# A change to a kernel

A Trainium2 kernel in raw Bass. Each change is traced through the code before it is run; then its result is given, and at the end why.

## The inputs

From the reference program:

~~~python
D_MODEL = 2048
BATCH = 1
SEQ = 512
DEPTH = 1
GRID_W = 64
CTX_LEN = 256
D_MIX = D_MODEL
D_FOURIER = D_MIX // 2
N_FOURIER_GROUPS = 4
FOURIER_GROUP = D_FOURIER // N_FOURIER_GROUPS
D_LRU = D_MIX - D_FOURIER
N_LRU_HEADS = 8
LRU_HEAD = D_LRU // N_LRU_HEADS
LRU_CONV = 4
LRU_C = 8.0
D_FF = 5632
FFN_CONV = 3
N_MOD = 6
EPS = 1e-6
POS_BASE = 10000.0
kernel_name = "hybrid_fourier_rglru_dit_block"
_drawn_inputs = setup_inputs
def setup_inputs(seed: int = 0) -> dict:
    key = jax.random.key(seed)
    ks = jax.random.split(key, 32)
    f32 = jnp.float32
    nrm = lambda k, shape, s: jax.random.normal(k, shape, f32) * s
    u = jax.random.uniform(ks[16], (DEPTH, 2, D_LRU), f32, 0.9, 0.999)
    a_base = u ** (1.0 / LRU_C)
    lam = jnp.log(a_base) - jnp.log1p(-a_base)
    return {
        "x": nrm(ks[0], (BATCH, SEQ, D_MODEL), 1.0),
        "c": nrm(ks[1], (BATCH, D_MODEL), 1.0),
        "ctx": nrm(ks[2], (BATCH, CTX_LEN, D_MODEL), 1.0),
        "c_ctx": nrm(ks[3], (D_MODEL,), 1.0),
        "w_ada": nrm(ks[4], (DEPTH, D_MODEL, N_MOD * D_MODEL), 0.5 * D_MODEL ** -0.5),
        "b_ada": nrm(ks[5], (DEPTH, N_MOD * D_MODEL), 0.01),
        "g_mix_pre": 1.0 + nrm(ks[6], (DEPTH, D_MODEL), 0.02),
        "g_mix_post": 1.0 + nrm(ks[7], (DEPTH, D_MODEL), 0.02),
        "g_ffn_pre": 1.0 + nrm(ks[8], (DEPTH, D_MODEL), 0.02),
        "g_ffn_post": 1.0 + nrm(ks[9], (DEPTH, D_MODEL), 0.02),
        "w_in": nrm(ks[10], (DEPTH, D_MODEL, D_FOURIER + 2 * D_LRU), D_MODEL ** -0.5),
        "conv_lru_w": nrm(ks[11], (DEPTH, LRU_CONV, D_LRU), LRU_CONV ** -0.5),
        "conv_lru_b": nrm(ks[12], (DEPTH, D_LRU), 0.01),
        "w_rec_gate": nrm(ks[13], (DEPTH, 2, N_LRU_HEADS, LRU_HEAD, LRU_HEAD), LRU_HEAD ** -0.5),
        "b_rec_gate": nrm(ks[14], (DEPTH, 2, D_LRU), 0.01),
        "w_in_gate": nrm(ks[15], (DEPTH, 2, N_LRU_HEADS, LRU_HEAD, LRU_HEAD), LRU_HEAD ** -0.5),
        "b_in_gate": nrm(ks[17], (DEPTH, 2, D_LRU), 0.01),
        "lru_lambda": lam,
        "w_fourier": nrm(ks[18], (DEPTH, N_FOURIER_GROUPS, FOURIER_GROUP, FOURIER_GROUP), FOURIER_GROUP ** -0.5),
        "b_fourier": nrm(ks[19], (DEPTH, D_FOURIER), 0.01),
        "w_out": nrm(ks[20], (DEPTH, D_MIX, D_MODEL), D_MIX ** -0.5),
        "w_up": nrm(ks[21], (DEPTH, D_MODEL, 2 * D_FF), D_MODEL ** -0.5),
        "conv_ffn_w": nrm(ks[22], (DEPTH, FFN_CONV, 2 * D_FF), FFN_CONV ** -0.5),
        "conv_ffn_b": nrm(ks[23], (DEPTH, 2 * D_FF), 0.01),
        "w_down": nrm(ks[24], (DEPTH, D_FF, D_MODEL), D_FF ** -0.5),
    }
def setup_inputs(seed=0):
    import zlib
    import numpy as np
    out = dict(_drawn_inputs(seed))
    spreads = {}
    factors = {'ctx': 5.817,
     'b_ada': 4.136,
     'g_mix_pre': 7.998,
     'g_mix_post': 8.0,
     'g_ffn_pre': 24.392,
     'g_ffn_post': 31.977,
     'conv_lru_b': 8.0,
     'b_rec_gate': 64.0,
     'b_in_gate': 64.0,
     'b_fourier': 64.0,
     'conv_ffn_b': 49.079}
    for name, (base, spread) in spreads.items():
        noise = np.random.default_rng([zlib.crc32(name.encode()), seed]).standard_normal(out[name].shape)
        drawn = base * np.exp(spread * noise) if base else spread * noise
        out[name] = __import__('jax').numpy.asarray(drawn.astype(out[name].dtype))
    for name, factor in factors.items():
        out[name] = (out[name] * factor).astype(out[name].dtype)
    return out
~~~

## The kernel

This version passes the check below. Parts that the changes do not touch are left out, as marked.

~~~python
from contextlib import ExitStack
import numpy as np
import concourse.bass as bass
from concourse import mybir
F32 = mybir.dt.float32
F32R = mybir.dt.float32r
ALU = mybir.AluOpType
ACT = mybir.ActivationFunctionType
ds = bass.ds
P = 128
D = 2048
KT = D // P
L = 512
# ... lines 14 to 31 left out
OUT_H = {}
for _m in range(4):
    OUT_H[_m] = (UF[-1] + 2 + _m, UF[-1] + 6 + _m)
for _m in range(4, KT):
    OUT_H[_m] = (UF[-1] + 10 + 2 * (_m - 4), UF[-1] + 11 + 2 * (_m - 4))
FIRST = 3
UP, DOWN = {}, {}
_n = OUT_H[KT - 1][1] + 1
FFN0 = _n
# ... lines 41 to 53 left out
H = L // 2
# ... lines 55 to 66 left out
LAST = [(_m, 0, L) for _m in range(4)] + [(_m, 0, H) for _m in range(4, KT)] + [(_m, H, L) for _m in range(4, KT)]
SPLIT = KT
DOWN_TILE = {DOWN[_c] + _u: KT * _c + 2 * _u + 2 for _c in range(NCH) for _u in range(KT // 2)}
COUNT = {}
for _n in range(UNITS):
    COUNT[_n] = _n + 1 - sum(_d <= _n for _d in DOWN_TILE)
AFTER_OUT = {0: (), 1: (), 2: (OUT_H[4][1],), 3: OUT_H[5]}
# ... lines 74 to 80 stand in the diff
ASLOTS = 3
ACOL = 1024
COLS = (0, 1, 2, 4, 3, 6, 7)
STRIPS = 5
EARLY = 8
STRIPS_AT = {OUT_H[4][1]: (0, 1)}
for _i in range(2, EARLY):
    STRIPS_AT[OUT_H[_i + 5][0]] = (_i,)
FFN_ADA = 5
ADA_RING = []
for _q in range(len(COLS) * KT):
# ... lines 92 to 98 stand in the diff
ADA_FREE = (0, 1, 2, 0, 3, 5, 6)
SUM_AFTER = {7: 2, 11: 3}
TAKE_AT = {8: 2, 12: 3}
ADA_OUT = (0, 0, 1, 2, 3, 3, 3, 4, 4, 4, 4, 3, 3, 3, 2, 0)
# ... lines 103 to 107 left out
for _name, _n in (("ones", P), ("ident", P), ("pick", 4), ("quarters", 4), ("cond", 2 * KT), ("b_ada", 6 * KT), ("g_mix_pre", KT), ("g_mix_post", KT),
# ... lines 109 to 120 left out
class Chain:
    def __init__(self, eng, sem):
        self.eng, self.sem, self.k = eng, sem, 0
    def step(self, ins):
        ins.then_inc(self.sem, 1)
# ... lines 126 to 128 left out
def build(nc, x1_d, x_t, ctx_t, par_d, late_d, stream, ada0, adabg, gates_d, tabs_d, wf_d, out_t):
    ctx = ExitStack()
    with ctx:
        def sem(name):
            return ctx.enter_context(nc.semaphore(name))
# ... lines 134 to 141 left out
        mod_x = sbuf(ctx, "mod_x", [P, 6 * KT])
# ... lines 143 to 148 left out
        late_raw, h_hi = twice(ctx, "late_raw", "h_hi", [P, KT, L])
        x0, h_lo = twice(ctx, "x0", "h_lo", [P, KT, L])
# ... lines 151 to 158 left out
        def tile(t, k, a=0, b=L):
            return t[:, ds(k * L + a, b - a)]
        ones, ident, pick, quarters = pcol("ones"), pcol("ident"), pcol("pick"), pcol("quarters")
        gain_x, gain_c, gain_y, gain_f, gain_d = (gain[:, KT * i:KT * i + KT] for i in range(5))
# ... lines 163 to 209 left out
        with ExitStack() as s:
            x1 = sbuf(s, "x1", [P, KT, L])
        t_raw, t_lo = twice(fin, "t_raw", "t_lo", [P, 4, 3 * H])
        t_hi = sbuf(fin, "t_hi", [P, 4, 3 * H], F32R)
# ... lines 214 to 216 left out
        acc = sbuf(fin, "acc", [P, KT * L])
        with ExitStack() as s:
            late_par = sbuf(s, "late_par", [P, NLATE])
            sq1 = sbuf(s, "sq1", [P, 2, L])
            ss1 = sbuf(s, "ss1", [P, L])
            ss_z = sbuf(s, "ss_z", [P, L])
# ... lines 223 to 240 left out
        def hi_unit(n):
# ... lines 242 to 244 left out
            return h_hi[:, 2 * i:2 * i + 2, :].rearrange("p k l -> p (k l)")
        def lo_unit(n):
# ... lines 247 to 249 left out
            return h_lo[:, 2 * i:2 * i + 2, :].rearrange("p k l -> p (k l)")
        def sums_of(n):
            if WSUM[n]:
                return sums1_raw[:, :], sums1_hi[:, :], sums1_lo[:, :]
# ... lines 254 to 259 stand in the diff
            return ada_raw0[:, :] if s == 0 else ada_raw12[:, s - 1, :]
        def sq_home(k):
            if k % 6 < 2:
                return sq0[:, k % 6, :]
            home = ada_raw0 if k % 6 < 4 else ada_acc0
# ... lines 265 to 267 left out
        def strip_raw(i):
            if i < EARLY:
                return acc[:, ds((12 + 2 * (i % 2)) * L, 2 * L)]
# ... lines 271 to 275 left out
        bank = [ctx.enter_context(nc.psum_tensor(f"bank{i}", [P, 512], F32)) for i in range(8)]
# ... lines 277 to 292 left out
        x_posed, sq_done, sq_added = sem("x_posed"), sem("sq_done"), sem("sq_added")
# ... lines 294 to 298 left out
        xz_added, diag_made, spread = sem("xz_added"), sem("diag_made"), sem("spread")
# ... lines 300 to 318 left out
        yc_rounded, yc_ready, y_copied = sem("yc_rounded"), sem("yc_ready"), sem("y_copied")
        h2_pre, h2_rounded, h2_ready = (sem(n) for n in ("h2_pre", "h2_rounded", "h2_ready"))
# ... lines 321 to 345 left out
        OUT_BANK = (0, 1, 3, 4)
# ... lines 347 to 349 left out
        def _(sp):
            def load_unit(n):
                if n >= UNITS - KEPT:
                    sp.wait_ge(*used(DOWN[NCH - 1] - 1))
                elif BEFORE[n] >= 0:
                    sp.wait_ge(*used(BEFORE[n]))
                sp.dma_start(raw_unit(n), stream[n]).then_inc(raw_sem(n)[0], 16)
            def load_a0(u):
                if u >= A0SLOTS:
                    sp.wait_ge(a0_used, u - A0SLOTS + 1)
                sp.dma_start(ada0_raw[:, u % A0SLOTS, :], ada0[u]).then_inc(a0_in[u % A0SLOTS], 16)
            sp.dma_start(x0[:, 0:4, :], x_t[:, 0:4, :]).then_inc(x_in[0], 16)
            sp.dma_start(pos0[:, :], late_d[:, NCONV:NLATE]).then_inc(pos_in, 16)
            sp.dma_start(par[:, :], par_d).then_inc(par_in, 16)
            for i in range(1, 4):
                sp.dma_start(x0[:, 4 * i:4 * i + 4, :], x_t[:, 4 * i:4 * i + 4, :]).then_inc(x_in[i], 16)
            for i in range(2):
                sp.dma_start(c0[:, 8 * i:8 * i + 8, :], ctx_t[:, 8 * i:8 * i + 8, :]).then_inc(c_in[i], 16)
# ... lines 368 to 373 left out
            for h in range(HEADS):
                if h > 0:
                    sp.wait_ge(gates_done, 2 * h)
                sp.dma_start(g_raw[:, :], gates_d[h]).then_inc(gate_in, 16)
                for n in range(SLOT0 + 4 * h + 4, SLOT0 + 4 * h + 8):
                    load_unit(n)
            def load_strip(i):
                if i > 1:
                    sp.wait_ge(strip_used, i - 1)
                sp.dma_start(strip_raw(i), adabg[STRIPS * KT + i]).then_inc(strip_in[i % 2], 16)
            def load_late_strips():
                sp.wait_ge(*used(OUT_H[KT - 1][1]))
                for i, half_of in enumerate((x0, late_raw)):
                    at = STRIPS * KT + EARLY + 4 * i
                    sp.dma_start(half_of[:, KT // 2:KT, :].rearrange("p (i k) l -> p i (k l)", k=2),
                                 adabg[at:at + 4].rearrange("i p c -> p i c")).then_inc(strip_late[i], 16)
            for n in range(SLOT0 + 4 * HEADS + 4, UNITS):
                load_unit(n)
                if n in STRIPS_AT:
                    if n == OUT_H[4][1]:
                        sp.wait_ge(yc_ready, KT)
                    for i in STRIPS_AT[n]:
                        load_strip(i)
                if n == FFN0 + 3:
# ... lines 398 to 404 stand in the diff
                sp.dma_start(half_of[:, KT // 2:KT, :], x1_d[:, 8 * i:8 * i + 8, :]).then_inc(x1_in_again, 16)
            for i in range(2 * KT):
                k, at = i % KT, i // KT * H
                if i < KT:
                    sp.wait_ge(out_pool, i + 1)
                else:
                    sp.wait_ge(out_ready, i - KT + 1)
                sp.dma_start(out_t[:, k, at:at + H], x1_back(k)[:, at:at + H]).then_inc(stored, 16)
            sp.wait_ge(stored, 16 * 2 * KT)
        @block.gpsimd
        def _(pool):
# ... lines 416 to 445 left out
            for i in range(4):
                pool.dma_start(x1[:, 4 * i:4 * i + 4, :], x_t[:, 4 * i:4 * i + 4, :]).then_inc(x1_in[i], 16)
# ... lines 448 to 450 left out
            for k in range(KT):
                pool.wait_ge(tail_scaled, k + 1)
                x = x1_back(k)[:, 0:H]
                nc.gpsimd.tensor_tensor(x, x, tile(acc, k, 0, H), ALU.add).then_inc(out_pool, 1)
        @block.scalar
        def _(act):
# ... lines 457 to 468 left out
            def square(dst, src, n, fewer=0):
                if n > 1:
                    act.wait_ge(sq_added, n - 1 + fewer)
                a.activation(dst, src, ACT.Square).then_inc(sq_done, 1)
            def std(b, rms):
                a.activation(rms, b[:, 0:rms.shape[-1]], ACT.Sqrt, bias=eps[:, :], scale=1.0 / D).then_inc(std_done, 1)
# ... lines 475 to 481 left out
            for k in range(KT):
                act.wait_ge(x_posed, k // 4 + 1)
                if k >= 12:
                    act.wait_ge(sq_added, 8 + 2 * ((k - 12) // 2))
                elif k >= 6:
                    act.wait_ge(sq_added, k - 5)
                a.activation(sq_home(k), x0[:, k, :], ACT.Square).then_inc(sq_done, 1)
            def square_c(k):
# ... lines 490 to 493 left out
                elif k > 1:
                    act.wait_ge(sq_added, KT - 2)
# ... lines 496 to 498 left out
            act.wait_ge(sq_added, KT)
# ... lines 500 to 510 left out
            def round_h(c):
                for k in range(2 * c, 2 * c + 2):
                    act.wait_ge(h_pre, 2 * k + 1)
                    a.activation(h_hi[:, k, :], x0[:, k, :], ACT.Identity, bias=mod_x[:, k:k + 1]).then_inc(h_rounded, 1)
                    act.wait_ge(h_pre, 2 * k + 2)
                    a.activation(hc_hi[:, k, :], c0[:, k, :], ACT.Identity, bias=mod_c[:, k:k + 1]).then_inc(h_rounded, 1)
# ... lines 517 to 527 left out
            def seeds(h):
                taps, bias = pcol("lru_conv_w", h * 4 + 2, 1), pcol("lru_conv_b", h, 1)
# ... lines 530 to 533 left out
                a.activation(xc[:, h % 2, C:C + L], bx[:, :], ACT.Identity, bias=bias, scale=taps).then_inc(xc_seed, 1)
                a.activation(xc[:, h % 2, 0:C], bc[:, 0:C], ACT.Identity, bias=bias, scale=taps).then_inc(xc_seed, 1)
            def sigmoids(h, d):
# ... lines 537 to 543 left out
                a.activation(lru_i[:, d, 0:C], bank[7][:, C:2 * C], ACT.Sigmoid, bias=bi).then_inc(gates_read, 1)
# ... lines 545 to 620 left out
            def round_yc(n):
# ... lines 622 to 624 left out
                a.activation(h_hi[:, n, :], src, ACT.Copy).then_inc(yc_rounded, 1)
# ... lines 626 to 678 left out
            def out_tile(m):
                act.wait_ge(*used(OUT_H[m][1]))
                b = bank[OUT_BANK[m % 4]]
                if m == KT - 1:
                    a.activation(tile(acc, m), b[:, :], ACT.Copy).then_inc(y_copied, 1)
                square(sq1[:, 0, :], b[:, :], KT + 2 * m)
                if m > 0:
                    act.wait_ge(sq_added, KT + 2 * m)
                a.activation(sq1[:, 1, :], b[:, :], ACT.Square, scale=gain_y[:, m:m + 1]).then_inc(sq_done, 1)
                if m < KT - 1:
                    a.activation(tile(acc, m), b[:, :], ACT.Copy).then_inc(y_copied, 1)
            act.wait_ge(yc_ready, KT)
            act.wait_ge(z_scale, 1)
            for m in range(KT):
                out_tile(m)
                hi(*AFTER_OUT[m])
            act.wait_ge(sums_y, 1)
            a.activation(tot[:, 4:8], bank[7][:, 0:4], ACT.Sqrt, bias=eps[:, :], scale=1.0 / D).then_inc(std_done, 1)
            act.wait_ge(x1_total, 1)
            a.activation(tot[:, 12:16], tot[:, 8:12], ACT.Sqrt, bias=eps[:, :], scale=1.0 / D).then_inc(std_done, 1)
# ... lines 699 to 706 stand in the diff
                    a.activation(ada_acc1[:, 0:2 * P], bank[2][:, 0:2 * P], ACT.Copy).then_inc(strip_copied, 1)
            def seed(src, dst, at, done):
                a.activation(dst, src, ACT.Identity, bias=lcol(late_par, "ffn_conv_b", at, 1),
                             scale=lcol(late_par, "ffn_conv_w", at * 3 + 1, 1)).then_inc(done, 1)
# ... lines 711 to 720 left out
            def seeds_of(n):
                if n > 1:
                    act.wait_ge(ffn_split, n - 1)
                if n < CH:
                    b = UP_BANK(n)
                    gate, value = bank[b[0]][:, :], bank[b[1]][:, :]
                    act.wait_ge(*used(FFN0 + 3 * FIRST + n if n < FIRST else UP[0, n] + 3))
# ... lines 728 to 739 left out
            for n in range(FIRST):
                u = FFN0 + 3 * FIRST + n
# ... lines 742 to 750 left out
            a.activation(first_of_two(h_hi[:, KT // 2:KT, :]), first_of_two(acc[:, KT // 2 * L:KT * L].rearrange("p (k l) -> p k l", l=L)),
# ... lines 752 to 755 left out
            def copy_first(n):
                act.wait_ge(*used(UP[n // CH, n % CH] + 2))
                act.wait_ge(conv_v, n)
                a.activation(up_sum[:, 0:H], bank[UP_BANK(n)[2]][:, 0:H], ACT.Copy).then_inc(first_copied, 1)
# ... lines 760 to 776 left out
            def tail_root(half):
                act.wait_ge(totals, half + 1)
                a.activation(tot[:, 2 * half:2 * half + 2], bank[4 + half][:, 0:2], ACT.Sqrt, bias=eps[:, :], scale=1.0 / D).then_inc(std_done, 1)
# ... lines 780 to 794 left out
        def _(pe):
# ... lines 796 to 803 left out
            for k in range(6):
                pe.wait_ge(sq_done, k + 1)
                t.matmul(bank[0][:, :], ones, sq_home(k), start=k == 0, stop=False).then_inc(sq_added, 1)
            for i in range(5):
                pe.wait_ge(sq_paired, i + 1)
                t.matmul(bank[0][:, :], ones, sq_home(7 + 2 * i), start=False, stop=i == 4).then_inc(sq_added, 2)
# ... lines 810 to 826 left out
            def add_c(k):
                pe.wait_ge(csq_done, k + 1)
                t.matmul(bank[1][:, 0:C], ones, csq_home(k), start=k == 0, stop=k == KT - 1).then_inc(csq_added, 1)
# ... lines 830 to 882 left out
            def half(out, n, which):
                pe.wait_ge(lo_done, n + 1)
                for j in range(8):
                    k = 8 * which + j
                    mm = three(out, *block_of(n, j), h_hi[:, k, :], h_lo[:, k, :], k == 0, k == KT - 1)
                mm.then_inc(unit_used, 1)
# ... lines 889 to 1013 left out
            def out_rest(*ks):
                for k in ks:
                    pe.wait_ge(yc_ready, k + 1)
                for m in range(4):
                    n = OUT_H[m][1]
                    pe.wait_ge(lo_done, n + 1)
                    for k in ks:
                        mm = three(bank[OUT_BANK[m]][:, :], *block_of(n, k - 8), h_hi[:, k, :], h_lo[:, k, :], False, k == KT - 1)
# ... lines 1022 to 1061 left out
                    mm = t.matmul(bank[2][32 * q:32 * q + 1, 0:256], csil[:, 2 * i:2 * i + 1], strip_raw(i)[:, 256 * q:256 * q + 256],
                                  start=i == 0, stop=i == KT - 1, tile_position=(0, 32 * q))
                mm.then_inc(strip_used, 1)
            def turn_strips():
                pe.wait_ge(strip_copied, 1)
# ... lines 1067 to 1092 stand in the diff
            token_sums(sq1[:, 1, :], bank[1], False, True).then_inc(sums_z, 1)
            pe.wait_ge(xz_added, KT)
            token_sums(ss_xz, bank[6], True, True).then_inc(sums_xz, 1)
# ... lines 1096 to 1103 stand in the diff
                    k = 4 * kg + j
                    pe.wait_ge(h2_ready, k + 1)
                    for pair in pairs:
                        b = UP_BANK(pair)
                        for i in range(2):
                            mm = three(bank[b[i]][:, :], *block_of(FFN0 + FIRST * kg + pair, 4 * i + j), h_hi[:, k, :], h_lo[:, k, :],
# ... lines 1110 to 1125 left out
            def four_tiles(n, kg, b, first, last):
                pe.wait_ge(lo_done, n + 1)
                for j in range(4):
                    k = 4 * kg + j
                    for i in range(2):
                        mm = three(bank[b[i]][:, :], *block_of(n, 4 * i + j), h_hi[:, k, :], h_lo[:, k, :], k == first, k == last)
                mm.then_inc(unit_used, 1)
            def seven_products(n, w, b):
# ... lines 1134 to 1141 left out
                for ab in range(2):
                    q = 2 * w + ab
                    k = KT // 2 + 2 * q
                    b11, b21 = ((h_hi[:, i, 0:H], h_lo[:, i, 0:H]) for i in (k, k + 1))
                    b22 = h_hi[:, k + 1, H:L], h_lo[:, k + 1, H:L]
                    t4 = t_hi[:, q, 2 * H:3 * H], t_lo[:, q, 2 * H:3 * H]
                    product(common[:, 0:H], block_of(n, ab), b11, q == 0, False)
# ... lines 1149 to 1191 left out
            for i, kg in enumerate((2, 3, 0, 1)):
# ... lines 1193 to 1199 left out
            def last_down(i, ks):
                m, a0, a1 = LAST[i]
                for k in ks:
                    mm = three(bank[m % 4][:, 0:a1 - a0], *block_of(DOWN[c] + m // 2, CH * (m % 2) + k), act_hi[:, k, a0:a1],
                               act_lo[:, k, a0:a1], k == 0, k == CH - 1)
                if k == CH - 1:
                    mm.then_inc(down_done, 1)
            def tail_totals(half):
                pe.wait_ge(sq_added, 3 * KT - 2 + (len(LAST) if half else SPLIT))
                for j in range(2):
                    at = half * H + P * j
# ... lines 1211 to 1217 stand in the diff
            for i in range(4):
                pe.wait_ge(lo_done, DOWN[c] + i // 2 + 1)
                last_down(i, range(CH - 1))
            pe.wait_ge(ffn_split, FT)
# ... lines 1222 to 1235 left out
        def _(dve):
            chain = Chain(dve, dve_chain)
            v = nc.vector
            def lo(*units):
                for n in units:
                    dve.wait_ge(hi_done, n + 1)
                    if n in WSUM:
                        v.tensor_tensor(lo_unit(n), raw_unit(n), hi_unit(n).bitcast(F32), ALU.subtract)
                        raw, high, low = sums_of(n)
                        v.tensor_tensor(low, raw, high.bitcast(F32), ALU.subtract).then_inc(lo_done, 1)
                    else:
                        v.tensor_tensor(lo_unit(n), raw_unit(n), hi_unit(n).bitcast(F32), ALU.subtract).then_inc(lo_done, 1)
            def add_square(ss, sq, n, first=False, fewer=0):
                dve.wait_ge(sq_done, n + 1)
                if first:
                    v.tensor_copy(ss, sq).then_inc(sq_added, 1)
                else:
                    dve.wait_ge(sq_added, n + fewer)
                    v.tensor_tensor(ss, ss, sq, ALU.add).then_inc(sq_added, 1)
# ... lines 1255 to 1259 left out
            def eat_ada(blocks):
                nonlocal eaten
                for _i in range(blocks):
# ... lines 1263 to 1266 left out
                    dst, scale = ada_acc(n), csil[:, 2 * k:2 * k + 1]
                    if k == 0:
                        if ADA_FREE[n]:
                            dve.wait_ge(ada_summed, ADA_FREE[n])
                        v.tensor_scalar(dst, ada_raw(s), scale, None, ALU.mult).then_inc(ada_eaten, 1)
                    else:
                        dve.wait_ge(ada_eaten, q)
                        v.scalar_tensor_tensor(dst, ada_raw(s), scale, dst, ALU.mult, ALU.add).then_inc(ada_eaten, 1)
                    eaten += 1
            def take_ada(n, b, col=0):
                dve.wait_ge(ada_summed, n + 1)
                at = 2 * KT + 8 * COLS[n]
                v.tensor_tensor(mod_x[:, at:at + 8], b[:, col:col + 8], pcol("b_ada", at, 8), ALU.add).then_inc(ada_read, 1)
# ... lines 1280 to 1298 left out
            def modulate(c):
# ... lines 1300 to 1309 left out
                for k in range(2 * c, 2 * c + 3):
# ... lines 1311 to 1315 left out
                    if k > 2 * c:
# ... lines 1317 to 1320 left out
                        v.scalar_tensor_tensor(hc_lo[:, j, :], c0[:, j, :], mod_c[:, j:j + 1], hc_hi[:, j, :].bitcast(F32),
                                               ALU.add, ALU.subtract).then_inc(h_ready, 1)
# ... lines 1323 to 1346 left out
            def convolve(h):
                bx, bc = ux_bank(h)
                dve.wait_ge(xc_seed, 2 * h + 2)
                for tap, off in ((0, -2), (1, -1), (3, 1)):
                    w = pcol("lru_conv_w", h * 4 + tap, 1)
                    for b, at, n in ((bx, C, L), (bc, 0, C)):
                        first, last = max(0, -off), min(n, n - off)
                        dst = xc[:, h % 2, at + first:at + last]
                        if tap:
                            chain.wait()
                        ins = v.scalar_tensor_tensor(dst, b[:, first + off:last + off], w, dst, ALU.mult, ALU.add)
                        if tap == 3 and at == 0:
                            ins.then_inc(xc_done, 1)
# ... lines 1360 to 1373 left out
            def finish_head(h):
                for d in range(2):
# ... lines 1376 to 1379 left out
                    if d == 0:
                        ins = v.tensor_tensor_scan(lru_u[:, d, :], lru_r[:, d, :], lru_i[:, d, :], 0.0, ALU.mult, ALU.add)
                    else:
# ... lines 1383 to 1386 left out
                        ins = v.tensor_tensor_scan(o, a, b, lru_u[:, d, 0:1], ALU.mult, ALU.add)
                    ins.then_inc(scan_done, 1)
# ... lines 1389 to 1393 left out
            def split_chan():
                dve.wait_ge(chan_hi_done, 1)
                v.tensor_tensor(chan_lo[:, :, :], chan_raw[:, :, :], chan_hi[:, :, :].bitcast(F32), ALU.subtract).then_inc(chan_lo_done, 1)
            def split_tok():
                dve.wait_ge(tok_hi_done, 1)
                v.tensor_tensor(tok_lo[:, :, :], tok_raw[:, :, :], tok_hi[:, :, :].bitcast(F32), ALU.subtract).then_inc(tok_lo_done, 1)
            def split_wf(g):
                dve.wait_ge(wf_hi_done, g + 1)
                v.tensor_tensor(wf_lo[:, :, :], wf_raw[:, :, :], wf_hi[:, :, :].bitcast(F32), ALU.subtract).then_inc(wf_lo_done, 1)
# ... lines 1403 to 1405 left out
            def fourier_input(n):
# ... lines 1407 to 1418 left out
                v.tensor_tensor(eo_lo[:, t, :, :], eo[:, :, :], eo_hi[:, t, :, :].bitcast(F32), ALU.subtract).then_inc(eo_split, 1)
            def split_m(g):
                for t in range(2):
                    dve.wait_ge(m_rounded, g * 2 + t + 1)
                    v.tensor_tensor(m_lo[:, t, :], bank[M_BANK[t]][:, :], m_hi[:, t, :].bitcast(F32), ALU.subtract).then_inc(m_split, 1)
            def split_p(g):
                for t in range(2):
                    dve.wait_ge(p_rounded, g * 2 + t + 1)
                    v.tensor_tensor(p_lo[:, t, :], bank[P_BANK[t]][:, :], p_hi[:, t, :].bitcast(F32), ALU.subtract).then_inc(p_split, 1)
            def read_nyq(g):
# ... lines 1429 to 1436 left out
                bias = pcol("b_fourier", g * 2, 2)
# ... lines 1438 to 1458 left out
            def split_yc(*tiles):
                for n in tiles:
                    src = tile(y_lru, n) if n < HEADS else tile(y_four, n - HEADS)
                    dve.wait_ge(yc_rounded, n + 1)
                    v.tensor_tensor(h_lo[:, n, :], src, h_hi[:, n, :].bitcast(F32), ALU.subtract).then_inc(yc_ready, 1)
# ... lines 1464 to 1466 left out
            for h in range(HEADS):
                n0 = SLOT0 + 4 * h
                dve.wait_ge(xc_round, h + 1)
                v.tensor_tensor(xc_lo[:, :], xc[:, h % 2, :], xc_hi[:, :].bitcast(F32), ALU.subtract).then_inc(xc_split, 1)
# ... lines 1471 to 1474 left out
                v.tensor_tensor(g_lo[:, :], g_raw[:, :], g_hi[:, :].bitcast(F32), ALU.subtract).then_inc(gate_lo, 1)
# ... lines 1476 to 1532 left out
            v.tensor_tensor(gain_y, mod_x[:, 2 * KT:3 * KT], pcol("g_mix_post"), ALU.mult).then_inc(z_scale, 1)
# ... lines 1534 to 1550 left out
            def place(i):
                dve.wait_ge(x1_in[i // 2], 16)
                v.tensor_tensor(*positions(x1, late_par, 2 * i, 2), ALU.add).then_inc(x_posed, 1)
            def cross(k):
                dve.wait_ge(y_copied, k + 1)
                dve.wait_ge(x_posed, 4 + k // 2 + 1)
                if k == 0:
                    v.scalar_tensor_tensor(ss_xz[:, :], tile(acc, k), gain_y[:, k:k + 1], x1[:, k, :],
                                           ALU.mult, ALU.mult).then_inc(xz_added, 1)
                else:
                    dve.wait_ge(xz_added, k)
                    chain.step(v.scalar_tensor_tensor(prod[:, :], tile(acc, k), gain_y[:, k:k + 1], x1[:, k, :], ALU.mult, ALU.mult))
# ... lines 1563 to 1566 left out
            for m in range(KT - 1):
                n = KT + 2 * m
                add_square(ss1[:, :], sq1[:, 0, :], n, first=m == 0)
                add_square(ss_z[:, :], sq1[:, 1, :], n + 1, first=m == 0)
                lo(*AFTER_OUT[m][:2])
# ... lines 1572 to 1578 left out
                lo(*AFTER_OUT[m][2:])
                if m in TAKE_AT:
                    take_ada(TAKE_AT[m], bank[5])
            dve.wait_ge(y_copied, KT)
            dve.wait_ge(x_posed, 12)
            dve.wait_ge(xz_added, KT - 1)
            chain.step(v.scalar_tensor_tensor(prod[:, :], tile(acc, KT - 1), gain_y[:, KT - 1:KT], x1[:, KT - 1, :], ALU.mult, ALU.mult))
            chain.wait()
            v.tensor_tensor(ss_xz[:, :], ss_xz[:, :], prod[:, :], ALU.add).then_inc(xz_added, 1)
            dve.wait_ge(ada_read, FFN_ADA - 1)
# ... lines 1589 to 1599 stand in the diff
            dve.wait_ge(sums_xz, 1)
            dve.wait_ge(sums_z, 1)
            chain.step(v.tensor_tensor(q, r1, bank[1][:, 0:4], ALU.mult))
            chain.wait()
# ... lines 1604 to 1606 left out
            chain.wait()
            v.tensor_tensor(q, q, tot[:, 0:4], ALU.add).then_inc(x1_total, 1)
            def residual(k):
                chain.step(v.scalar_tensor_tensor(tile(acc, k), tile(acc, k), gain_y[:, k:k + 1], bank[5][:, :], ALU.mult, ALU.mult))
# ... lines 1611 to 1620 stand in the diff
                turned_cols = bank[7][:, 8:16].rearrange("p (j q) -> p q j", j=2)
                new = mod_x[:, at:at + 8].rearrange("p (q j) -> p q j", j=2)
                bias = pcol("b_ada", at, 8).rearrange("p (q j) -> p q j", j=2)
                v.tensor_tensor(new, turned_cols, bias, ALU.add).then_inc(strip_read, 1)
                dve.wait_ge(strip_read, 1)
                chain.step(v.scalar_tensor_tensor(gain_f[:, half_k:KT], mod_x[:, at:at + 8], 1.0, pcol("g_ffn_pre", half_k, half_k),
                                                  ALU.add, ALU.mult))
            for k in range(KT):
                if k == 5:
# ... lines 1630 to 1642 stand in the diff
                                                  ALU.mult, ALU.add))
                chain.wait()
                v.scalar_tensor_tensor(dst[:, 0:L - 1], b[:, 1:L], lcol(late_par, "ffn_conv_w", at * 3 + 2, 1), dst[:, 0:L - 1],
                                       ALU.mult, ALU.add).then_inc(done, 1)
            def split_act(n, q):
                dve.wait_ge(ffn_round, n + 1)
                v.tensor_tensor(act_lo[:, q, :], cg[:, q % 2, :], act_hi[:, q, :].bitcast(F32), ALU.subtract).then_inc(ffn_split, 1)
            shifts = mod_x[:, 3 * KT + KT // 2:4 * KT]
            apart = small[:, 0:4]
            by_two = shifts.rearrange("p (q two) -> p q two", two=2)
            chain.step(v.tensor_tensor(apart, by_two[:, :, 1], by_two[:, :, 0], ALU.subtract))
            chain.wait()
            dve.wait_ge(x1_kept, 16 * 4)
            for q in range(4):
                k = KT // 2 + 2 * q
                a1, a2, b1, b2 = tile(acc, k, 0, H), tile(acc, k, H, L), tile(acc, k + 1, 0, H), tile(acc, k + 1, H, L)
                shift = shifts[:, 2 * q + 1:2 * q + 2]
                t2, t3, t4 = (t_raw[:, q, i * H:i * H + H] for i in range(3))
                chain.step(v.scalar_tensor_tensor(t3, b2, apart[:, q:q + 1], a2, ALU.add, ALU.subtract))
                chain.wait()
                chain.step(v.tensor_tensor(a2, a2, a1, ALU.subtract))
                chain.wait()
                chain.step(v.scalar_tensor_tensor(t2, b2, shift, a2, ALU.add, ALU.subtract))
                chain.wait()
                v.scalar_tensor_tensor(t4, b1, shift, t2, ALU.add, ALU.subtract).then_inc(t_made, 1)
            for q in range(4):
                dve.wait_ge(t_rounded, q + 1)
                v.tensor_tensor(t_lo[:, q, :], t_raw[:, q, :], t_hi[:, q, :].bitcast(F32), ALU.subtract).then_inc(t_ready, 1)
# ... lines 1671 to 1683 left out
            def sum_blocks(n):
# ... lines 1685 to 1700 left out
                v.tensor_tensor(r3, r2, s2, ALU.subtract).then_inc(blocks_summed, 1)
# ... lines 1702 to 1718 left out
            def add_down(c, m):
                dve.wait_ge(down_done, c * KT + m + 1)
                if c == 0:
                    v.tensor_copy(tile(acc, m), bank[4 + m % 4][:, :]).then_inc(down_added, 1)
                else:
                    v.tensor_tensor(tile(acc, m), tile(acc, m), bank[4 + m % 4][:, :], ALU.add).then_inc(down_added, 1)
# ... lines 1725 to 1734 left out
            v.tensor_tensor(first_of_two(h_lo[:, KT // 2:KT, :]), first_of_two(acc[:, KT // 2 * L:KT * L].rearrange("p (k l) -> p k l", l=L)),
                            first_of_two(h_hi[:, KT // 2:KT, :]).bitcast(F32), ALU.subtract).then_inc(t_ready, 1)
# ... lines 1737 to 1741 left out
            for c in range(1, NCH):
                for p in range(CH):
# ... lines 1744 to 1755 left out
                    if u + 5 in WSUM:
# ... lines 1757 to 1759 left out
                        lo(u + 5)
                    else:
                        lo(u + 5)
                        common_sums(n)
                        lo(u + 6)
                    if p == 0:
# ... lines 1766 to 1768 left out
                        lo(d + 3)
# ... lines 1770 to 1772 left out
                        for m in range(KT):
                            add_down(c - 1, m)
                            if m in (3, 5, 7, 9, 11):
                                lo(d + 4 + (m - 3) // 2)
# ... lines 1777 to 1780 left out
                        lo(d + 9)
            assert eaten == len(COLS) * KT
            chain.step(v.tensor_tensor(gain_d, mod_x[:, 5 * KT:6 * KT], pcol("g_ffn_post"), ALU.mult))
# ... lines 1784 to 1786 left out
            lo(DOWN[c] + 3)
            multiply(FT - 1)
            split_act(FT - 1, CH - 1)
            def add_last(i):
                m, a0, a1 = LAST[i]
                dve.wait_ge(down_done, c * KT + i + 1)
                v.tensor_tensor(tile(acc, m, a0, a1), tile(acc, m, a0, a1), bank[m % 4][:, 0:a1 - a0], ALU.add).then_inc(down_added, 1)
            def last_square(i):
                _, a0, a1 = LAST[i]
                add_square(ss2[:, a0:a1], cg[:, i % 2, 0:a1 - a0], i + 3 * KT, first=(i == 0), fewer=-2)
            def tail_factor(half):
                rms = tot[:, 2 * half:2 * half + 2]
                inverse_rms(4 + half, rms)
                for j in range(2):
                    at = half * H + P * j
                    ins = v.tensor_scalar(cv[:, at:at + P], ident, tot[:, 2 * half + j:2 * half + j + 1], None, ALU.mult)
# ... lines 1803 to 1809 stand in the diff
            for i in range(len(LAST)):
                add_last(i)
                if i > 0:
                    last_square(i - 1)
                if i < KEPT:
                    lo(DOWN[c] + 4 + i)
# ... lines 1816 to 1826 left out
            for k in range(KT):
                scale(1, (k,))
                dve.wait_ge(tail_scaled, KT + k + 1)
                x = x1_back(k)[:, H:L]
                v.tensor_tensor(x, x, tile(acc, k, H, L), ALU.add).then_inc(out_ready, 1)
def dft_tables():
# ... lines 1833 to 1840 left out
    for t, table in enumerate((np.cos(turn) * scale, np.sin(turn) * scale, np.cos(turn_tok), sines)):
# ... lines 1842 to 1880 left out
    both = np.stack([w_up[:FIRST], w_up[FT:FT + FIRST]]).reshape(2, FIRST, 2, P, 2, 4 * P)
# ... lines 1882 to 1931 left out
~~~

## The check

Each version is built for the chip and then run in the instruction-level simulator with its race detector on. The run must end, and the outputs must be finite and agree with the reference within bounds. A version can fail by a data race, a semaphore race, a deadlock, NaN or inf, wrong values, a read of memory that it has not written, or a refusal by the build. The simulator fills memory that was never written with NaN and refuses most reads of bytes that still belong to an earlier tile. The race detector takes semaphore waits and drains, with what follows from them, as order. Queue order serves between TensorE's matmuls and transposes, except in the row-tile case below; on another engine it does not order a compute instruction's write after an earlier compute instruction's read, whatever the distance. It also counts as data races, when nothing orders them, two engines on one PSUM bank and 32-partition quadrant, reads included; two matmuls from different row tiles of one tiling mode into one bank and quadrant; and two Pool instructions in which different Q7 cores both read or both write the same 16 partitions, the cores being counted from each operand's start partition. A wait on an engine's compute instruction covers its earlier compute instructions. Most reads of SBUF or PSUM bytes last written under another tensor's name are refused, padding included.

## Change 1, to the kernel above

~~~diff
--- before.py
+++ after.py
@@ -74,7 +74,7 @@
 for _m in range(4, KT):
     AFTER_OUT[_m] = (OUT_H[_m][0] + 4, OUT_H[_m][0] + 5)
 AFTER_OUT[KT - 2] = (FFN0, FFN0 + 1)
-AFTER_OUT[KT - 1] = (FFN0 + 2,)
+AFTER_OUT[KT - 1] = ()
 NADA = 8
 A0UNITS = KT // 2
 A0SLOTS = 12
@@ -92,7 +92,7 @@
     _s = _q % ASLOTS if _q < FFN_ADA * KT else 0
     _before = [_j for _j in range(_q) if ADA_RING[_j][0] == _s]
     ADA_RING.append((_s, len(_before) + 1, _before[-1] if _before else -1))
-AFTER_H2 = {1: (FFN0 + 3,), 3: (FFN0 + 4,), 5: (FFN0 + 5,), 7: (FFN0 + 6,), 8: (FFN0 + 7,), 11: (FFN0 + 8,), 12: (FFN0 + 9,), 14: (FFN0 + 10,),
+AFTER_H2 = {1: (FFN0 + 2,), 2: (FFN0 + 3,), 3: (FFN0 + 4,), 5: (FFN0 + 5,), 7: (FFN0 + 6,), 8: (FFN0 + 7,), 11: (FFN0 + 8,), 12: (FFN0 + 9,), 14: (FFN0 + 10,),
             15: (FFN0 + 11,)}
 CROSS_AT = ((), (), (), (), (0, 1), (2, 3), (4, 5), (6, 7), (8,), (9,), (10,), (11,), (12,), (13,), (14,), ())
 ADA_SLOT = (4, 4, 4, 4, 0, 4, 4, 4)
@@ -254,6 +254,8 @@
             return w_raw[:, SUMS0, 0:NSUM], w_hi[:, SUMS0, 0:NSUM], w_lo[:, SUMS0, 0:NSUM]
         def x1_back(k):
             return (late_raw if k < KT // 2 else x0)[:, KT // 2 + k % 8, :]
+        def halves_of_first(k):
+            return ((0, H), (H, L)) if k == 0 else ((0, L),)
         def first_of_two(x):
             return x.rearrange("p (q two) l -> p q two l", two=2)[:, :, 0, H:L]
         def ada_raw(s):
@@ -398,7 +400,7 @@
                     load_late_strips()
                 if n - FFN0 in (6, 8, 9, 11):
                     i = (6, 8, 9, 11).index(n - FFN0)
-                    sp.wait_ge(h2_pre, 4 * i + 4)
+                    sp.wait_ge(h2_pre, 4 * i + 5)
                     sp.dma_start(x1_d[:, 4 * i:4 * i + 4, :], x1[:, 4 * i:4 * i + 4, :]).then_inc(x1_kept, 16)
             sp.wait_ge(x1_kept, 16 * 4)
             for i, half_of in enumerate((late_raw, x0)):
@@ -699,8 +701,9 @@
             act.wait_ge(late_in, 16)
             for k in range(KT):
                 shift = mod_x[:, 3 * KT + k:3 * KT + k + 1]
-                act.wait_ge(h2_pre, k + 1)
-                a.activation(h_hi[:, k, :], tile(acc, k), ACT.Identity, bias=shift).then_inc(h2_rounded, 1)
+                for a0, a1 in halves_of_first(k):
+                    act.wait_ge(h2_pre, k + (a1 + H) // L + (k > 0))
+                    a.activation(h_hi[:, k, a0:a1], tile(acc, k, a0, a1), ACT.Identity, bias=shift).then_inc(h2_rounded, 1)
                 hi(*AFTER_H2.get(k, ()))
                 if k == 3:
                     act.wait_ge(strip_used, KT)
@@ -1067,26 +1070,27 @@
                 for j in range(2):
                     mm = t.matmul(bank[7][:, 8 + 4 * j:12 + 4 * j], ada_acc1[:, P * j:P * j + P], quarters, start=True, stop=True)
                 mm.then_inc(strip_turned, 1)
+            def token_sums(ss, b, start, stop):
+                for j in range(4):
+                    mm = t.matmul(b[:, j:j + 1], ss[:, P * j:P * j + P], ones[:, 0:1], start=start and j == 0, stop=stop and j == 3)
+                return mm
             for m in range(4, KT):
                 pe.wait_ge(sq_done, KT + 2 * (m - 4) + 2)
                 pe.wait_ge(y_copied, m - 3)
-                for which in range(2):
-                    half(bank[OUT_BANK[m % 4]][:, :], OUT_H[m][which], which)
+                half(bank[OUT_BANK[m % 4]][:, :], OUT_H[m][0], 0)
+                if m == KT - 1:
+                    pe.wait_ge(sq_added, KT + 2 * m)
+                    token_sums(ss1, bank[7], True, False)
+                    pe.wait_ge(y_copied, m - 1)
+                    token_sums(ss_z, bank[1], True, False)
+                half(bank[OUT_BANK[m % 4]][:, :], OUT_H[m][1], 1)
                 if m < 4 + EARLY:
                     strip(m - 4)
                 if m in SUM_AFTER:
                     sum_ada(SUM_AFTER[m], bank[5])
-            def token_sums(ss, b, start, stop):
-                for j in range(4):
-                    mm = t.matmul(b[:, j:j + 1], ss[:, P * j:P * j + P], ones[:, 0:1], start=start and j == 0, stop=stop and j == 3)
-                return mm
-            def spread_tokens(diag, b):
-                t.matmul(b[:, :], ones, diag, start=True, stop=True).then_inc(spread, 1)
+            def spread_tokens(diag, b, a0=0, a1=L):
+                t.matmul(b[:, a0:a1], ones, diag[:, a0:a1], start=True, stop=True).then_inc(spread, 1)
             last = KT + 2 * KT
-            pe.wait_ge(sq_added, last - 2)
-            token_sums(ss1, bank[7], True, False)
-            pe.wait_ge(y_copied, KT - 1)
-            token_sums(ss_z, bank[1], True, False)
             pe.wait_ge(sq_done, last - 1)
             token_sums(sq1[:, 0, :], bank[7], False, True).then_inc(sums_y, 1)
             pe.wait_ge(sq_done, last)
@@ -1096,8 +1100,9 @@
             pe.wait_ge(ada_read, FFN_ADA - 1)
             pe.wait_ge(diag_made, 1)
             spread_tokens(ss1[:, :], bank[5])
-            pe.wait_ge(diag_made, 2)
-            spread_tokens(ss_z[:, :], bank[6])
+            for i in range(2):
+                pe.wait_ge(diag_made, 2 + i)
+                spread_tokens(ss_z[:, :], bank[6], H * i, H * i + H)
             def first_pairs(kg, pairs, which=range(4)):
                 pe.wait_ge(lo_done, FFN0 + FIRST * kg + pairs[-1] + 1)
                 for j in which:
@@ -1211,7 +1216,7 @@
                     mm = t.matmul(bank[4 + half][:, j:j + 1], ss2[:, at:at + P], ones[:, 0:1], start=True, stop=True)
                 mm.then_inc(totals, 1)
             def tail_spread(half):
-                pe.wait_ge(diag_made, 3 + half)
+                pe.wait_ge(diag_made, 4 + half)
                 t.matmul(bank[6 + half][:, 0:H], ones, cv[:, half * H:half * H + H], start=True, stop=True).then_inc(spread, 1)
             pe.wait_ge(ffn_split, FT - 1)
             pe.wait_ge(sum_v, FT - 1 - CH)
@@ -1589,11 +1594,10 @@
             half_k = KT // 2
             chain.step(v.scalar_tensor_tensor(gain_f[:, 0:half_k], mod_x[:, 4 * KT:4 * KT + half_k], 1.0, pcol("g_ffn_pre", 0, half_k),
                                               ALU.add, ALU.mult))
-            def diagonal(dst, col):
-                for j in range(4):
+            def diagonal(dst, col, blocks=range(4)):
+                for j in blocks:
                     ins = v.tensor_scalar(dst[:, P * j:P * j + P], ident, tot[:, col + j:col + j + 1], None, ALU.mult)
                 ins.then_inc(diag_made, 1)
-            lo(FFN0 + 2)
             inverse_rms(2, tot[:, 4:8])
             q, r1 = tot[:, 8:12], tot[:, 4:8]
             diagonal(ss1, 4)
@@ -1611,10 +1615,10 @@
                 chain.wait()
                 chain.step(v.tensor_tensor(x1[:, k, :], x1[:, k, :], tile(acc, k), ALU.add))
             inverse_rms(3, tot[:, 12:16])
-            diagonal(ss_z, 12)
+            diagonal(ss_z, 12, range(2))
+            diagonal(ss_z, 12, range(2, 4))
             dve.wait_ge(spread, 1)
             residual(0)
-            dve.wait_ge(spread, 2)
             def take_strips():
                 at = 2 * KT + 8 * STRIPS
                 dve.wait_ge(strip_turned, 1)
@@ -1630,13 +1634,19 @@
                     take_strips()
                     take_ada(4, bank[7], 16)
                 chain.wait()
-                v.scalar_tensor_tensor(tile(acc, k), x1[:, k, :], gain_f[:, k:k + 1], bank[6][:, :],
-                                       ALU.mult, ALU.mult).then_inc(h2_pre, 1)
-                if k + 1 < KT:
+                for i, (a0, a1) in enumerate(halves_of_first(k)):
+                    dve.wait_ge(spread, 2 + i if k == 0 else 3)
+                    v.scalar_tensor_tensor(tile(acc, k, a0, a1), x1[:, k, a0:a1], gain_f[:, k:k + 1], bank[6][:, a0:a1],
+                                           ALU.mult, ALU.mult).then_inc(h2_pre, 1)
+                if 0 < k < KT - 1:
                     residual(k + 1)
-                dve.wait_ge(h2_rounded, k + 1)
-                v.scalar_tensor_tensor(h_lo[:, k, :], tile(acc, k), mod_x[:, 3 * KT + k:3 * KT + k + 1],
-                                       h_hi[:, k, :].bitcast(F32), ALU.add, ALU.subtract).then_inc(h2_ready, 1)
+                for i, (a0, a1) in enumerate(halves_of_first(k)):
+                    dve.wait_ge(h2_rounded, k + 2 if k else 1 + i)
+                    ins = v.scalar_tensor_tensor(h_lo[:, k, a0:a1], tile(acc, k, a0, a1), mod_x[:, 3 * KT + k:3 * KT + k + 1],
+                                                 h_hi[:, k, a0:a1].bitcast(F32), ALU.add, ALU.subtract)
+                ins.then_inc(h2_ready, 1)
+                if k == 0:
+                    residual(1)
                 lo(*AFTER_H2.get(k, ()))
             def convolve_ffn(b, dst, at, done):
                 chain.step(v.scalar_tensor_tensor(dst[:, 1:L], b[:, 0:L - 1], lcol(late_par, "ffn_conv_w", at * 3, 1), dst[:, 1:L],
@@ -1803,7 +1813,7 @@
                 ins.then_inc(diag_made, 1)
             def scale(half, ks):
                 at = half * H
-                dve.wait_ge(spread, 3 + half)
+                dve.wait_ge(spread, 4 + half)
                 for k in ks:
                     piece = tile(acc, k, at, at + H)
                     v.scalar_tensor_tensor(piece, piece, gain_d[:, k:k + 1], bank[6 + half][:, 0:H], ALU.mult, ALU.mult).then_inc(tail_scaled, 1)
~~~

### Trace

1. The diff, hunk by hunk.
- `AFTER_OUT[KT - 1]` becomes empty, which takes unit FFN0+2 out of that place.
- `AFTER_H2` takes FFN0+2 at k=1 and FFN0+3 at k=2.
- New helper `halves_of_first`: two column halves for k=0, one full row otherwise.
- SP waits on `h2_pre` for 4i+5 before it stores x1.
- ACT writes `h_hi[:, k, a0:a1]` per piece, with a new `h2_pre` threshold.
- PE: `token_sums` is defined earlier, and its ss1 (bank 7) and ss_z (bank 1) calls sit between the two halves of m=15. `spread_tokens` takes a column range.
- PE spreads ss_z into bank 6 as two matmuls, on `diag_made` 2 and 3.
- `tail_spread` waits for 4+half.
- DVE: `diagonal` takes blocks, and `lo(FFN0 + 2)` goes.
- DVE makes the ss_z diagonal in two calls, and the wait on `spread` 2 is removed.
- DVE's h2 loop works in pieces for k=0, and `residual(1)` moves to the end of trip 0.
- `scale` waits on `spread` for 4+half.

2. Unit FFN0+2. Does the move break the order of the counts? ACT's `hi(*AFTER_H2.get(k, ()))` and DVE's `lo(*AFTER_H2.get(k, ()))` use the same table. The order is FFN0 and FFN0+1 at m=14, +2 at k=1, +3 at k=2, +4 at k=3, which stays ascending. SP loads all of them before its first x1 wait at FFN0+6, so ACT and DVE can reach k=3 and free that wait. No cycle appears.

3. SP's counter. `h2_pre` is 2 after k=0 and k+2 after each later k. For i=0 the rows are 0..3, and after k=3 the count is 5 = 4·0+5. For i=3, after k=15, it is 17 = 4·3+5. The totals match.

4. Token sums between the halves of m=15. `pe.wait_ge(sq_added, KT + 2 * m)` is 46, which the DVE loop reaches after m=14's two additions (16+30). ACT's m=14 work needs only `used(OUT_H[14][1])`, which PE has already issued. DVE's adds for m=14 stand before `lo(*AFTER_OUT[m][:2])`, so the printed lines hold no deadlock.

Is bank 1 free? It held m=13. `y_copied` m-1 = 14 is m=13's copy, ACT's last read of that bank, and a wait on it covers the two earlier squares. The open accumulation group of m=15 is in `OUT_BANK[3]` = bank 4, so `start=True` in banks 7 and 1 clears no bits of bank 4. Earlier users of bank 7 are in left-out lines and are not guessed at. ss1 and ss_z are not changed again after m=14's adds until the diagonals, which follow the sums.

5. Counters `spread` and `diag_made`. The ss1 diagonal gives `diag_made` 1 and `spread` 1. The ss_z halves give 2 and 3 on both, and the tail 4 and 5. `tail_spread` and `scale` both use 4+half, so these agree.

6. ACT's threshold in the h2 loop: `act.wait_ge(h2_pre, k + (a1 + H) // L + (k > 0))`, with H=256 and L=512.
- k=0, first half: a1=256, (256+256)//512 = 1, so it waits for 1.
- k=0, second half: a1=512, (512+256)//512 = 768//512 = 1, so it waits for 1 again.
- k=1: 1+1+1 = 3, right. k=7: 9, right. k=15: 17, right.

DVE's second half of row 0 raises the count to 2. ACT's second activation reads `tile(acc, 0, 256, 512)` with a wait that the first half alone meets. Is it closed by something else? Between the two activations ACT has only that wait. `hi` comes after both.

7. The other side of that read. DVE writes `tile(acc, 0, 256, 512)` after `dve.wait_ge(spread, 3)`, from x1 and bank 6. Nothing on ACT waits for that write: `h2_pre` ≥ 1 covers DVE's work up to the first half only. So ACT's read and DVE's write of acc columns 256..511 are unordered. ACT may also read the residual's intermediate value there. DVE's later `h2_rounded` wait for 2 comes after its write and cannot order it before ACT's read.

8. Bank 6. PE's loop issues the matmul on columns 0:256 (`spread` 2), then, on `diag_made` 3, the matmul on columns 256:512 (`spread` 3). DVE makes both diagonals, runs `residual(0)`, and at i=0 does `dve.wait_ge(spread, 2 + i if k == 0 else 3)` with 2, then reads `bank[6][:, 0:256]`.

Can PE's second matmul be in flight then? It waits only for `diag_made` 3, which DVE raised before `residual(0)`. DVE's wait for 2 covers the first matmul only. Both accesses touch bank 6 in all four quadrants. As the Trainium skill's PSUM page states, disjoint columns of one bank and quadrant still collide, so separate columns give no protection. This is a second unordered pair.

9. The remaining loop. `h2_rounded`: DVE waits for 1 and 2 at k=0 and k+2 afterwards, and ACT raises it 17 times, so that agrees. `h2_ready` rises once per k, after the second h_lo piece for k=0. `residual(1)` at the end of trip 0 and `residual(k+1)` for k=1..14 cover rows 1..15. `chain.wait()` at each trip precedes the read of x1. The new slices are fp32 or fp32r pieces with legal start addresses, and each scalar_tensor_tensor takes at most one PSUM tensor.

10. Weighing. Two pairs are unordered on every schedule: ACT's read of acc row 0's second half against DVE's write, and PE's second spread into bank 6 against DVE's read of its first half. The bank 6 pair comes first in program order. Both are data races. A stale acc value could also spoil numbers, but the detector is expected to report the race first. The forecast is a data race.

Verdict before the run: it fails with a data race (chance of passing: 3 in 100).

### Result

The version failed with a data race.

~~~text
PsumBankConflict: PSUM bank conflict (core 0): DVE READ(bank6) and the earlier PE WRITE(bank6) both use PSUM bank 6, partitions 0-31, and nothing orders them: the earlier instruction is PE instruction #3206 and engine DVE is only synchronized with PE instructions through #3205.
Prior Instruction I-7047 :  PE Matmult wait:S[diag_made]>=3 out=[dt.float32@bank6_set+256:[[512, 128], [1, 256]]] in=[dt.float32@ss_z_set+256:[[512, 128], [1, 256]], dt.float32@par_set:[[552, 128], [1, 128]]] start_tensor_calc=True stop_tensor_calc=True tile_size=(128, 128) tile_position=(0, 0)  update:S[spread]++1
Current Instruction I-17072 : DVE TensorScalarPtr wait:S[spread]>=2 out=[dt.float32@acc_set:[[8192, 128], [1, 256]]] in=[dt.float32@x1_set:[[8192, 128], [1, 256]], dt.float32@gain_set+48:[[80, 128], [1, 1]], dt.float32@bank6_set:[[512, 128], [1, 256]]] op0=AluOpType.mult reverse0=False op1=AluOpType.mult reverse1=False apply_transpose=False is_tensor_scalar_addr=False is_scalar_tensor_tensor=True is_tensor_tensor_scan=False negate_second_output=False  update:S[h2_pre]++1
~~~

## Trying a fix

Step 8 found it: Matmult I-7047 on `diag_made` 3 writes bank 6 columns 256:512 while I-17072, with `spread` >= 2, reads 0:256. DVE must wait for `spread` 3. Steps 6 and 7 found the second fault: ACT's threshold for row 0's second half must be 2.

~~~diff
--- before.py
+++ after.py
@@ -703,5 +703,5 @@
                 shift = mod_x[:, 3 * KT + k:3 * KT + k + 1]
                 for a0, a1 in halves_of_first(k):
-                    act.wait_ge(h2_pre, k + (a1 + H) // L + (k > 0))
+                    act.wait_ge(h2_pre, k + a1 // H)
                     a.activation(h_hi[:, k, a0:a1], tile(acc, k, a0, a1), ACT.Identity, bias=shift).then_inc(h2_rounded, 1)
                 hi(*AFTER_H2.get(k, ()))
@@ -1635,6 +1635,6 @@
                     take_ada(4, bank[7], 16)
                 chain.wait()
-                for i, (a0, a1) in enumerate(halves_of_first(k)):
-                    dve.wait_ge(spread, 2 + i if k == 0 else 3)
+                for a0, a1 in halves_of_first(k):
+                    dve.wait_ge(spread, 3)
                     v.scalar_tensor_tensor(tile(acc, k, a0, a1), x1[:, k, a0:a1], gain_f[:, k:k + 1], bank[6][:, a0:a1],
                                            ALU.mult, ALU.mult).then_inc(h2_pre, 1)
~~~

With `spread` at 3 both bank 6 matmuls have ended before either read, and DVE raised `diag_made` 3 earlier, so no cycle arises. `k + a1 // H` gives ACT 1 and 2 for row 0 and k+2 afterwards, which matches DVE's increments. The split diagonals, split row and early token sums stay. The remaining risk is a left-out user of banks 1 or 7, of `h2_pre`, or of the slot of FFN0+2; it weighs little. Chance of passing: 88 in 100.

The patched version passed the check.

The patched version passed the check, which confirms both new waits together and neither alone; it was not run on a chip. It cures both faults. It gives up one overlap: row 0's first half no longer starts before PE's second spread has ended. "DVE must wait for `spread` 3" is too strong: PE could instead hold its second matmul until `h2_pre` is 1.

## Why change 1 failed

The deciding rule comes from the message and from the Trainium skill's PSUM page: two engines on one bank and 32-partition quadrant collide, disjoint columns included. The kernel before the change wrote bank 6 in one matmul, and `dve.wait_ge(spread, 2)` covered it.

The second fault has its own rule: a wait for a count covers none of the work that the incrementing engine issues after the increment that reaches that count. Before the change, one `h2_pre` increment per row covered the whole row that ACT read.

On a chip an overlap would raise the collision error and mostly spoil the read. Whether the two overlap depends on timing, since `residual(0)` stands between (not run).

The trace in hindsight. The forecast was right. Step 8 decided it: it named the pair in the message, and step 10 rightly put it first. One sentence of step 4 is false, without harm to its conclusion: ACT's m=14 work needs more than `used(OUT_H[14][1])`, since `square` and `out_tile` also wait there for `sq_added` 43 and 44, which DVE's adds for m=13 meet.

Steps 6 and 7 named a second fault, which the run stopped too early to report. The patched version keeps the token sums between the halves of m=15, so that doubt in step 4 is settled for the checker. Step 4 left earlier users of bank 7 to left-out lines; step 2 passed over the waits in `load_unit`, whose table `BEFORE` is left out.

To carry over. When one matmul into a PSUM bank is split so that a reader can start on the first part, check that the reader's wait covers the later part too, or that the later matmul waits for the read, or that it goes to another bank or quadrant: separate columns of one bank and quadrant do not keep two engines apart. Evaluate a per-piece wait formula for each piece.
